# A change to a kernel

A Trainium2 kernel in raw Bass. Each change is traced through the code before it is run; then its result is given, and at the end why.

## The inputs

From the reference program:

~~~python
D_MODEL = 1024
BATCH = 1
SEQ = 2048
DEPTH = 1
DEC_BATCH = 1
DEC_SEQ = 64
PAST_LEN = 512
CHUNK = 64
Q_BLOCK = 128
MIX_WIDTH = D_MODEL
GLA_WIDTH = MIX_WIDTH // 2
GLA_HEADS = 4
GLA_DV = GLA_WIDTH // GLA_HEADS
GLA_DK = GLA_DV // 2
GLA_KEY = GLA_HEADS * GLA_DK
GATE_RANK = 16
GATE_NORM = 16.0
SB_WIDTH = MIX_WIDTH - GLA_WIDTH
SB_HEADS = 8
SB_HD = SB_WIDTH // SB_HEADS
D_FF = 4 * D_MODEL
EPS = 1e-6
SPLITS = (GLA_KEY, GLA_KEY, GLA_WIDTH, GLA_WIDTH, GATE_RANK, SB_WIDTH, SB_WIDTH, SB_WIDTH)
IN_COLS = sum(SPLITS)
SPLIT_IDX = [int(i) for i in np.cumsum(SPLITS)[:-1]]
kernel_name = 'gla_stickbreaking_hybrid_stream_step'
_drawn_inputs = setup_inputs
def setup_inputs(seed: int = 0) -> dict:
    key = jax.random.key(seed)
    ks = jax.random.split(key, 20)
    f32 = jnp.float32
    nrm = lambda k, s, sc: jax.random.normal(k, s, f32) * sc
    return {
        'x_prompt': nrm(ks[0], (BATCH, SEQ, D_MODEL), 1.0),
        'x_sample': nrm(ks[1], (DEC_BATCH, DEC_SEQ, D_MODEL), 1.0),
        'cache_sb_k': nrm(ks[2], (DEPTH, DEC_BATCH, PAST_LEN, SB_HEADS, SB_HD), 1.0),
        'cache_sb_v': nrm(ks[3], (DEPTH, DEC_BATCH, PAST_LEN, SB_HEADS, SB_HD), 1.0),
        'state_gla': nrm(ks[4], (DEPTH, DEC_BATCH, GLA_HEADS, GLA_DK, GLA_DV), 0.5),
        'norm1_g': 1.0 + nrm(ks[5], (DEPTH, D_MODEL), 0.02),
        'w_in': nrm(ks[6], (DEPTH, D_MODEL, IN_COLS), D_MODEL ** -0.5),
        'w_a2': nrm(ks[7], (DEPTH, GATE_RANK, GLA_KEY), GATE_RANK ** -0.5),
        'b_a2': nrm(ks[8], (DEPTH, GLA_KEY), 0.1),
        'q_norm_g': 1.0 + nrm(ks[9], (DEPTH, SB_HD), 0.02),
        'k_norm_g': 1.0 + nrm(ks[10], (DEPTH, SB_HD), 0.02),
        'gla_norm_g': 1.0 + nrm(ks[11], (DEPTH, GLA_DV), 0.02),
        'w_out': nrm(ks[12], (DEPTH, MIX_WIDTH, D_MODEL), MIX_WIDTH ** -0.5),
        'norm2_g': 1.0 + nrm(ks[13], (DEPTH, D_MODEL), 0.02),
        'w_up': nrm(ks[14], (DEPTH, D_MODEL, D_FF), D_MODEL ** -0.5),
        'w_down': nrm(ks[15], (DEPTH, D_FF, D_MODEL), D_FF ** -0.5),
    }
def setup_inputs(seed=0):
    import zlib
    import numpy as np
    out = dict(_drawn_inputs(seed))
    spreads = {}
    factors = {'q_norm_g': 52.858, 'gla_norm_g': 6.638, 'norm2_g': 3.265}
    for name, (base, spread) in spreads.items():
        noise = np.random.default_rng([zlib.crc32(name.encode()), seed]).standard_normal(out[name].shape)
        drawn = base * np.exp(spread * noise) if base else spread * noise
        out[name] = __import__('jax').numpy.asarray(drawn.astype(out[name].dtype))
    for name, factor in factors.items():
        out[name] = (out[name] * factor).astype(out[name].dtype)
    return out
~~~

## The kernel

This version passes the check below. Parts that the changes do not touch are left out, as marked.

~~~python
from collections import namedtuple
from contextlib import ExitStack
import concourse.bass as bass
from concourse import mybir
F32 = mybir.dt.float32
F32R = mybir.dt.float32r
ALU = mybir.AluOpType
ACT = mybir.ActivationFunctionType
AX = mybir.AxisListType
P = 128
D = 1024
KC = D // P
SEQ, DEC, PAST = 2048, 64, 512
TILES = SEQ // P + 1
ROWS = TILES * P
KEYS = SEQ + PAST + P
NEW_KEY_COL = SEQ + PAST
GLA_HEADS, DK, DV = 4, 64, 128
SB_HEADS, HD = 8, 64
# ... lines 20 to 27 left out
G_QK, G_V, G_GATE, SB_Q, SB_K, SB_V = range(6)
# ... lines 29 to 35 left out
ROWS_BEFORE = [sum(NTS[:b]) for b in range(NB + 1)]
NC = PAST // P
PAIRS = KC // 2
W_RING = 5
SLOT = 3 * KC * 227.0
LAST = TILES - 1
# ... lines 42 to 44 left out
Use = namedtuple("Use", "at key by")
class Pool:
# ... lines 47 to 51 left out
        done = self.ctx.__exit__(*a)
# ... lines 53 to 56 left out
    def sb(self, name, shape, dt=F32):
        return self.ctx.enter_context(self.nc.sbuf_tensor(f"{self.tag}_{name}", shape, dt))
    def ps(self, name, shape, dt=F32):
        return self.ctx.enter_context(self.nc.psum_tensor(f"{self.tag}_{name}", shape, dt))
    def sem(self, name):
        self.semaphores.append(self.nc.alloc_semaphore(f"{self.tag}_{name}"))
        return self.semaphores[-1]
    def sems(self, name, n):
        return [self.sem(f"{name}{i}") for i in range(n)]
    def block(self):
        return self.ctx.enter_context(self.nc.Block())
def raw(ap):
    return ap.bitcast(F32)
# ... lines 70 to 91 left out
        self.index = {u.key: k for k, u in enumerate(self.uses)}
        self.counts = {by: [sum(u.by == by for u in self.uses[:k + 1]) for k in range(len(self.uses))] for by in "AD"}
    def full(self, *key):
        return self.index[key] + 1
    def freed(self, *key):
        k = self.index[key]
        return self.counts[self.uses[k].by][k]
    def bank(self, *key):
        return self.index[key] % self.banks
    def at(self, *key):
        return self.uses[self.index[key]].at
# ... lines 103 to 105 left out
class Front:
    def __init__(self):
# ... lines 108 to 118 stand in the diff
            for j in range(NTS[b]):
# ... lines 120 to 125 left out
                tt += [Use(at + a, ("x", b, j, a), "D") for a in range(2)]
                tt.append(Use(self.end(b, G_V, j) + 40, ("la", b, j, 0), "D"))
# ... lines 128 to 134 stand in the diff
        for b in range(NB):
# ... lines 136 to 143 left out
    def start(self, b, g, j):
        return self.number[b, g, j] * SLOT
# ... lines 146 to 152 stand in the diff
        q, i = m // PAIRS, m % PAIRS
        if q == 0:
# ... lines 155 to 162 stand in the diff
    with Pool(nc, "fr") as m:
        idt = m.sb("idt", [P, P])
        gb = m.sb("gb", [P, D])
# ... lines 166 to 173 left out
        wh = m.sb("wh", [P, W_RING, 2, 512], F32R)
# ... lines 175 to 181 left out
        ss8 = m.sb("ss8", [P, 2, SB_HEADS])
# ... lines 183 to 190 stand in the diff
        ae = m.sb("ae", [P, P], F32R)
# ... lines 192 to 214 left out
        pj = m.ps("pj", [P, 4, 512])
        tt = m.ps("tt", [P, 2, 512])
# ... lines 217 to 219 left out
        s_wa, s_wah, s_wal = m.sem("wa"), m.sem("wah"), m.sem("wal")
        s_wr, s_wh, s_wl, s_wf = m.sems("wr", 2), m.sem("wh"), m.sem("wl"), m.sem("wf")
        s_pj, s_pja, s_pjd = m.sem("pj"), m.sem("pja"), m.sem("pjd")
# ... lines 223 to 231 stand in the diff
        s_lh, s_ll, s_kx, s_qx, s_qb, s_ke = [m.sem(n) for n in ("lh", "ll", "kx", "qx", "qb", "ke")]
        s_lv, s_as, s_st, s_si, s_so = [m.sem(n) for n in ("lv", "as", "st", "si", "so")]
        s_on, s_ss, s_ms, s_r, s_nm, s_sgg, s_mo, s_md = [m.sem(n) for n in ("on", "ss", "ms", "r", "nm", "sgg", "mo", "md")]
        block = m.block()
        def free(eng, ring, key, by_act, by_dve):
            by = ring.before(*key)
            if by is not None:
                eng.wait_ge(by_act if by[0] == "A" else by_dve, by[1])
        def slot_done(eng, s):
            eng.wait_ge(s_pj, plan.pj.full(*s))
# ... lines 242 to 247 stand in the diff
        @block.sync
        def _(sp):
# ... lines 250 to 276 left out
            def w_loads():
                for k in range(NW):
# ... lines 279 to 282 left out
                    g = q % NG
# ... lines 284 to 294 stand in the diff
                    sp.wait_ge(s_ttd, plan.tt.freed("la", b, j, 0))
                    sp.dma_start(rows(la, t), ld[:, t % 2]).then_inc(s_la[t % 2], 16)
            def kept_stores():
                for s, q in plan.kept.items():
# ... lines 299 to 305 stand in the diff
                    else:
# ... lines 307 to 331 stand in the diff
                    p = t % 2
# ... lines 333 to 345 left out
            def gate_loads():
                for t, (b, j) in enumerate(tiles):
                    yield plan.gla(t, 0.25)
                    kept_done(sp, (b, G_GATE, j))
                    if t:
                        sp.wait_ge(s_mo, t)
                    sp.dma_start(sg[:], rows(sgate, t)).then_inc(s_sg, 16)
            def mix_stores():
                for t in range(TILES):
                    yield plan.gla(t, 1.17)
                    sp.wait_ge(s_mo, t + 1)
                    sp.dma_start(rows(mix, t), on[:]).then_inc(s_md, 16)
            def states():
# ... lines 359 to 364 left out
                sp.dma_start(ns, state_in.rearrange("(a b) k v -> (b k) a v", b=2)).then_inc(s_si, 16)
                yield plan.gla(LAST, 1.0)
# ... lines 367 to 378 stand in the diff
        def _(pe):
# ... lines 380 to 403 left out
            def pieces():
                for use in plan.tt.uses:
# ... lines 406 to 409 left out
                    if kind == "x":
# ... lines 411 to 413 left out
                        for c in range(4):
# ... lines 415 to 423 stand in the diff
                            pe.wait_ge(s_wal, 1)
                        pe.wait_ge(s_ttd, plan.tt.freed("x", b, NTS[b] - 1 if a else (NTS[b] - 1) // 2, 1))
# ... lines 426 to 503 left out
        def _(act):
            act.preload_act_table_set("natural_log_exp_and_others")
            def constants():
                yield -70e3
                act.wait_ge(s_wa, 16)
                act.activation(wah[:, 0:KC * RANK], war, ACT.Copy).then_inc(s_wah, 1)
                yield 9000.0
                act.wait_ge(s_cl, 16 * (3 + GLA_HEADS))
                act.activation(am[:], ones[:, 0:DCOLS], ACT.Copy).then_inc(s_am, 1)
                act.activation(ae[:], ones[:, DCOLS:DCOLS + P], ACT.Copy).then_inc(s_am, 1)
# ... lines 514 to 524 left out
            def high_halves():
                for t, (b, j) in enumerate(tiles):
                    for a in range(2):
                        yield plan.tt.at("x", b, j, a) + 500
                        if a == 0 and b and j < NTS[b - 1]:
                            slot_done(act, (b - 1, NG - 1, j))
                        act.wait_ge(s_tt, plan.tt.full("x", b, j, a))
                        act.activation(xh[:, 4 * a:4 * a + 4, j * P:(j + 1) * P],
                                       tt[:, plan.tt.bank("x", b, j, a)].rearrange("p (c k) -> p c k", k=P), ACT.Copy).then_inc(s_xh, 1)
            def splits():
                for k in range(NW):
                    yield plan.split(k)
                    act.wait_ge(s_wr[k % 2], 16 * (k // 2 + 1))
                    if k >= W_RING:
                        pair_done(k - W_RING)
                    act.activation(wh[:, k % W_RING], wr[:, k % 2], ACT.Copy).then_inc(s_wh, 1)
# ... lines 541 to 564 left out
            def evacuations():
                for n, s in enumerate(plan.slots):
                    b, g, j = s
# ... lines 568 to 574 stand in the diff
                        act.activation(tmp[:, r % 2], bank, ACT.Square).then_inc(s_qs, 1)
                    elif g == G_GATE:
# ... lines 577 to 589 left out
                    else:
                        q = plan.kept[s]
# ... lines 592 to 617 stand in the diff
                    if t:
# ... lines 619 to 639 left out
            def gla_rows():
                for t in range(TILES):
# ... lines 642 to 650 left out
                    if t:
                        act.wait_ge(s_ss, 4 * t)
# ... lines 653 to 659 stand in the diff
# ... lines 660 to 662 left out
            def alr_halves():
                yield -69e3
                dve.wait_ge(s_wah, 1)
                dve.wait_ge(s_cs, 3)
                dve.tensor_tensor(wal[:, 0:KC * RANK], war, raw(wah[:, 0:KC * RANK]), ALU.subtract).then_inc(s_wal, 1)
            def norms():
                for t, (b, j) in enumerate(tiles):
                    yield x_at(t) - 3500
                    dve.wait_ge(s_rx, t + 1)
                    dve.scalar_tensor_tensor(out=xb[:, t % 3], in0=xb[:, t % 3], scalar=ssx[:, t % 3, 2:3], in1=gb[:],
                                             op0=ALU.mult, op1=ALU.mult).then_inc(s_xn, 1)
# ... lines 674 to 683 left out
            def rests():
                for k in range(NW):
                    yield plan.split(k) + 100
                    dve.wait_ge(s_wh, k + 1)
                    dve.tensor_tensor(wl[:, k % W_RING], wr[:, k % 2], raw(wh[:, k % W_RING]), ALU.subtract).then_inc(s_wl, 1)
# ... lines 689 to 699 left out
            def log_a():
                for t, (b, j) in enumerate(tiles):
                    yield plan.tt.at("la", b, j, 0) + 2500
                    dve.wait_ge(s_ae, 3 * t + 3)
                    if t >= 2:
                        dve.wait_ge(s_la[t % 2], 16 * (t // 2))
                    dve.scalar_tensor_tensor(out=ld[:, t % 2], in0=tt[:, plan.tt.bank("la", b, j, 0), 0:256], scalar=0.0, in1=lt[:, t % 2],
                                             op0=ALU.min, op1=ALU.subtract).then_inc(s_ttd, 1)
            def gates():
                for b in range(NB):
                    for j in range(NTS[b]):
                        s = b, G_GATE, j
                        q = plan.kept[s]
                        yield plan.end(*s) + 2200
                        dve.wait_ge(s_ge, 3 * (ROWS_BEFORE[b] + j) + 3)
# ... lines 715 to 722 stand in the diff
                        dve.wait_ge(s_qp, r - 1)
# ... lines 724 to 735 stand in the diff
                        kd[c % 2] += 1
                    dve.tensor_tensor(nq[:, c % 2].rearrange("p (h d) -> p h d", d=HD),
# ... lines 738 to 748 stand in the diff
                    dve.wait_ge(s_gpa, plan.gp.freed(f"pd{a}1", t))
# ... lines 750 to 813 left out
            def normed():
                for t in range(TILES):
                    yield plan.gla(t, 1.06)
# ... lines 817 to 823 stand in the diff
        def _(pool):
# ... lines 825 to 829 left out
            def constants():
                yield 3000.0
                pool.wait_ge(s_cg, 64)
                pool.tensor_scalar(g64[:, 0], g64[:, 0], HD ** -0.5, 1.0, ALU.mult, ALU.mult).then_inc(s_cs, 1)
                pool.wait_ge(s_cs, 4)
            def inverse_rms():
                for t in range(TILES):
# ... lines 837 to 840 left out
                    if t >= 3:
# ... lines 842 to 858 stand in the diff
                    o = nq[:, c % 2].rearrange("p (h d) -> p h d", d=HD)
                    g = s[1] - SB_Q
# ... lines 861 to 894 left out
MTS = [2, 4, 4, 4, 3]
MB = len(MTS)
# ... lines 897 to 899 left out
PROMPT = MTS[:-1] + [MTS[-1] - 1]
TOKENS = [n * P for n in MTS[:-1]] + [PROMPT[-1] * P + DEC]
FG = 256
FC = FG // P
NFG = D_FF // FG
OG = D // FG
# ... lines 906 to 908 left out
NK = SEQ // P
# ... lines 910 to 912 left out
    jobs = []
# ... lines 914 to 918 left out
    units = []
    for k, job in enumerate(jobs):
# ... lines 921 to 945 left out
        for part in range(1, len(up_banks(b, 0))):
# ... lines 947 to 974 left out
        self.use, self.start, self.end = {}, [], []
        self.u_end, self.d_end = [], []
        at = 0.0
        def bank(key, cost):
            self.use[key] = len(self.end)
            self.start.append(at)
            self.end.append(at + cost)
            return at + cost
        for kind, b, g, j in dense_order():
# ... lines 984 to 1010 left out
        first = [self.start[self.use["mix", b, 0, 0]] for b in range(MB)]
        last = [self.end[self.use["mix", b, 1 if b else MTS[0] - 1, 1]] for b in range(MB)]
        self.region = [(-100e3, 0.0)] + [(last[b], first[b + 1]) for b in range(MB - 1)]
    def full(self, *key):
        return self.use[key] + 1
# ... lines 1016 to 1019 left out
def weave(plan, ranges, streams, parts):
    for b in range(MB):
        lo, hi = plan.region[b]
        first, n = ranges[b]
        slots = n + 5
        for i in range(slots):
            s = i - 1
            def unit(k):
                return first + s - k if 0 <= s - k < n else None
            for k, part in enumerate(parts):
# ... lines 1030 to 1036 stand in the diff
    NU = len(units)
# ... lines 1038 to 1041 left out
    tiles_done = [sum(un.last for un in units[:k]) for k in range(NU + 1)]
    followed = [sum(not un.last for un in units[:k]) for k in range(NU + 1)]
    job_first = [min(k for k, un in enumerate(units) if un.job == q) for q in range(len(jobs))]
    job_last = [max(k for k, un in enumerate(units) if un.job == q) for q in range(len(jobs))]
# ... lines 1046 to 1052 stand in the diff
        dmr = m.sb("dmr", [P, P], F32R)
        gb = m.sb("gb", [P, D])
        half_pow = m.sb("half_pow", [P, 1])
# ... lines 1056 to 1067 stand in the diff
        xl = m.sb("xl", [P, KC, W], F32R)
# ... lines 1069 to 1077 left out
        th = m.sb("th", [P, 2, FC, W], F32R)
# ... lines 1079 to 1089 stand in the diff
        s_mg, s_x, s_yo = m.sems("mg", 2), m.sems("x", MT), m.sems("yo", MT)
        block = m.block()
# ... lines 1092 to 1096 left out
        def outs_done(b):
            return tiles_done[ranges[b][0] + ranges[b][1]]
# ... lines 1099 to 1106 left out
        def _(sp):
# ... lines 1108 to 1121 left out
            def load_v(k):
                job, p = jobs[k], k % 2
# ... lines 1124 to 1136 stand in the diff
                        i = b * UGENS + k
# ... lines 1138 to 1208 left out
        def _(pe):
# ... lines 1210 to 1236 left out
            def values(u):
# ... lines 1238 to 1240 left out
                if u == job_first[un.job]:
                    pe.wait_ge(s_v[p], v_need[un.job])
# ... lines 1243 to 1252 stand in the diff
                    pe.wait_ge(s_fd, k - BANKS + 1)
# ... lines 1254 to 1385 left out
        def _(act):
# ... lines 1387 to 1398 left out
            def softplus(u):
                n = units[u].n * P
                act.wait_ge(s_ab, u + 1)
                act.activation(a[:, u % 2, 0:n], a[:, u % 2, 0:n], ACT.Exp, scale=-1.0).then_inc(s_ex, 1)
                act.wait_ge(s_ex, u + 1)
                act.activation(a[:, u % 2, 0:n], a[:, u % 2, 0:n], ACT.Ln, bias=1.0).then_inc(s_ln, 1)
            def weights(u):
# ... lines 1406 to 1420 stand in the diff
                    act.wait_ge(s_ur, 16 * (i + 1))
# ... lines 1422 to 1471 left out
            def part0(u):
# ... lines 1473 to 1483 stand in the diff
        @block.vector
        def _(dve):
# ... lines 1486 to 1502 left out
            def scan(u):
# ... lines 1504 to 1509 left out
                if not un.last:
                    ins.then_inc(s_ss, 1)
# ... lines 1512 to 1523 stand in the diff
                    if kind in ("mix", "hid"):
# ... lines 1525 to 1565 left out
            def sums():
                for b in range(MB):
                    for gg in range(NFG):
                        for j in range(MTS[b]):
                            for n in range(2):
                                k = plan.use["down", b, gg, j, n]
                                yield plan.end[k]
                                dve.wait_ge(s_full, k + 1)
                                dve.wait_ge(s_fd, plan.full("down", b, gg - 1, j, n) if gg else plan.full("out", b, OG - 1, j))
# ... lines 1575 to 1586 stand in the diff
        @block.gpsimd
# ... lines 1588 to 1616 left out
    cols, masks = [], []
    for half in LEVELS:
        block = t // (2 * half) * (2 * half)
# ... lines 1620 to 1626 left out
    end = same & (j > t)
    return [np.ascontiguousarray(a, np.float32) for a in (np.concatenate(cols, 1), end, np.concatenate(masks, 1))]
def layer(nc, x, ck, cv, state_in, norm1, w_in, w_a2, b_a2, qg, kg, gla_g, w_out, norm2, w_up, w_down,
          ident, diag_mask, sum_mats, end_mat, score_mask, y, new_k, new_v, new_state):
    def scratch(name, *shape):
# ... lines 1632 to 1643 stand in the diff
    from concourse import mybir as _mybir
# ... lines 1645 to 1651 left out
    sum_mats, end_mat, score_mask = gla_constants(_np)
# ... lines 1653 to 1658 left out
    args = [nc.dram_tensor(name, a.shape, _mybir.dt.from_np(a.dtype), kind="ExternalInput").ap() for name, a in arrays.items()]
    outs = {"y": (SEQ + DEC, D), "new_k": (SEQ + DEC, 512), "new_v": (SEQ + DEC, 512), "new_state": (2, GLA_HEADS, DK, DV)}
    for name, shape in outs.items():
        args.append(nc.dram_tensor(f"out_{name}", shape, F32, kind="ExternalOutput").ap())
# ... lines 1663 to 1669 left out
~~~

## The check

Each version is built for the chip and then run in the instruction-level simulator with its race detector on. The run must end, and the outputs must be finite and agree with the reference within bounds. A version can fail by a data race, a semaphore race, a deadlock, NaN or inf, wrong values, a read of memory that it has not written, or a refusal by the build. The simulator fills memory that was never written with NaN and refuses most reads of bytes that still belong to an earlier tile.

## Change 1, to the kernel above

~~~diff
--- before.py
+++ after.py
@@ -108,11 +108,11 @@
         self.slots = [(b, g, j) for b in range(NB) for g in range(NG) for j in range(NTS[b])]
         self.number = {s: n for n, s in enumerate(self.slots)}
         self.end_all = len(self.slots) * SLOT
-        self.items = [("c", t) for t in range(NC)] + [s for s in self.slots if s[1] in (SB_Q, SB_K)]
+        self.items = [(kind, t) for t in range(NC) for kind in "cw"] + [s for s in self.slots if s[1] in (SB_Q, SB_K)]
         self.item = {s: c for c, s in enumerate(self.items)}
         kept = [s for s in self.slots if s[1] not in (SB_Q, SB_K)]
         self.kept = {s: q for q, s in enumerate(kept)}
-        by = {G_GATE: "D", SB_Q: "D", SB_K: "D"}
+        by = {G_GATE: "D", SB_Q: "D", SB_K: "D", SB_V: "D"}
         self.pj = Ring(4, [Use(self.start(*s), s, by.get(s[1], "A")) for s in self.slots])
         tt = []
         for b in range(NB):
@@ -128,7 +128,8 @@
             for a in range(2):
                 tt.append(Use(self.end(b, 0, 2 + a) + 60, ("alr", b, 0, a), "D"))
         for s in self.items:
-            tt += [Use(self.item_at(s) + 11000 + a, ("t", self.item[s], 0, a), "A") for a in range(2)]
+            if s[0] != "w":
+                tt.append(Use(self.item_at(s) + 8200, ("t", self.item[s], 0, 0), "D"))
         self.tt = Ring(2, tt)
         self.p0, self.T = [], []
         first = [self.start(b, G_GATE, 1) for b in range(NB)] + [self.end_all]
@@ -146,7 +147,7 @@
     def end(self, b, g, j):
         return self.start(b, g, j) + SLOT
     def item_at(self, s):
-        return self.end(0, G_V, 3) + s[1] * SLOT - 9000 if s[0] == "c" else self.end(*s)
+        return self.end(0, G_V, 3) + s[1] * SLOT + (SLOT / 2 if s[0] == "w" else 0) - 6000 if s[0] in ("c", "w") else self.end(*s)
     def gla(self, t, x):
         return self.p0[t] + x * self.T[t]
     def split(self, m):
@@ -155,8 +156,8 @@
             return -36e3 + 100 * i
         n = self.number[q // NG, q % NG, 0] - 1
         return n * SLOT + i * SLOT / PAIRS + 50 if i else n * SLOT - 2000
-def phase_front(nc, x, cache_k, norm_g, w_in, w_a2, b_a2, qg, kg, ident, gla_g, state_in, sum_mats, end_mat, score_mask,
-                qT, kT, new_k, new_v, gqk, gv, sgate, la, mix, new_state):
+def phase_front(nc, x, cache_k, cache_v, norm_g, w_in, w_a2, b_a2, qg, kg, ident, gla_g, state_in, sum_mats, end_mat, score_mask,
+                qT, kT, vs, new_k, new_v, gqk, gv, sgate, la, mix, new_state):
     plan = Front()
     tiles = [(b, j) for b in range(NB) for j in range(NTS[b])]
     NW = NB * NG * PAIRS
@@ -183,8 +184,9 @@
         ms8 = m.sb("ms8", [P, 2, SB_HEADS])
         r8 = m.sb("r8", [P, 2, SB_HEADS])
         nq = m.sb("nq", [P, 2, 512])
-        stk = m.sb("stk", [P, 2, SB_HEADS, 2, HD], F32R)
-        stT = m.sb("stT", [P, 2, SB_HEADS, P], F32R)
+        vst = m.sb("vst", [P, 2, SB_HEADS, 2, HD], F32R)
+        sth = m.sb("sth", [P, 2, 4, P], F32R)
+        stl = m.sb("stl", [P, 2, 4, P], F32R)
         ng = m.sb("ng", [P, 2, 512])
         ge = m.sb("ge", [P, 2, 512])
         am = m.sb("am", [P, DCOLS], F32R)
@@ -223,9 +225,11 @@
         s_tt, s_tta, s_ttd = m.sem("tt"), m.sem("tta"), m.sem("ttd")
         s_gp, s_gpa, s_gpd = m.sem("gp"), m.sem("gpa"), m.sem("gpd")
         s_ae, s_la = m.sem("ae"), m.sems("la", 2)
-        s_qs, s_qr, s_qp, s_qq, s_qg, s_qh, s_ql = [m.sem(n) for n in ("qs", "qr", "qp", "qq", "qg", "qh", "ql")]
-        s_ck = m.sems("ck", NC)
-        s_kd, s_sd, s_ngd = m.sems("kd", 2), m.sems("sd", 2), m.sems("ngd", 2)
+        s_qs, s_qr, s_qp, s_qq, s_qg, s_qh = [m.sem(n) for n in ("qs", "qr", "qp", "qq", "qg", "qh")]
+        s_ck = m.sems("ck", 2 * NC)
+        NI = 2 * NC
+        s_kd, s_sd, s_ngd, s_vd = m.sems("kd", 2), m.sems("sd", 2), m.sems("ngd", 2), m.sems("vd", 2)
+        s_vc, s_vh, s_vl = m.sem("vc"), m.sem("vh"), m.sem("vl")
         s_ge = m.sem("ge")
         s_am, s_sp = m.sem("am"), m.sem("sp")
         s_qk, s_lat, s_v, s_sg = m.sems("qk", 2), m.sems("lat", 2), m.sems("v", 2), m.sem("sg")
@@ -242,6 +246,14 @@
         def kept_done(eng, s):
             q = plan.kept[s]
             eng.wait_ge(s_ngd[q % 2], 16 * (q // 2 + 1))
+        columns = [c for c, s in enumerate(plan.items) if s[0] != "w"]
+        def item_buffer(c):
+            return columns.index(c) % 2
+        def consumed(eng, c):
+            if plan.items[c][0] == "w":
+                eng.wait_ge(s_vl, plan.items[c][1] + 1)
+            else:
+                eng.wait_ge(s_tt, plan.tt.full("t", c, 0, 0))
         def x_at(t):
             b, j = tiles[t]
             return plan.tt.at("x", b, j, 0)
@@ -284,11 +296,12 @@
                     sp.dma_start(wr[:, k % 2], w_in[i * 2 * P:(i + 1) * 2 * P, GROUP_COLS[g]:GROUP_COLS[g] + 512]
                                  .rearrange("(c p) n -> p c n", p=P)).then_inc(s_wr[k % 2], 16)
             def cache_loads():
-                for t in range(NC):
-                    yield plan.item_at(("c", t)) - 5000
-                    if t >= 2:
-                        sp.wait_ge(s_ql, t - 1)
-                    sp.dma_start(nq[:, t % 2], cache_k[t * P:(t + 1) * P].rearrange("p h d -> p (h d)")).then_inc(s_ck[t], 16)
+                for c, (kind, t) in enumerate(plan.items[:NI]):
+                    yield max(plan.item_at((kind, t)) - 4000, plan.item_at(plan.items[c - 2]) + (8900 if kind == "c" else 1300) if c >= 2 else 0.0)
+                    if c >= 2:
+                        consumed(sp, c - 2)
+                    src = cache_k[t * P:(t + 1) * P].rearrange("p h d -> p (h d)") if kind == "c" else cache_v[t * P:(t + 1) * P]
+                    sp.dma_start(nq[:, c % 2], src).then_inc(s_ck[c], 16)
             def log_a_stores():
                 for t, (b, j) in enumerate(tiles):
                     yield plan.tt.at("la", b, j, 0) + 3500
@@ -299,7 +312,10 @@
                     b, g, j = s
                     t = ROWS_BEFORE[b] + j
                     yield plan.end(*s) + (3500 if g == G_GATE else 1200)
-                    sp.wait_ge(s_pjd if g == G_GATE else s_pja, plan.pj.freed(*s))
+                    if g == SB_V:
+                        sp.wait_ge(s_vc, t + 1)
+                    else:
+                        sp.wait_ge(s_pjd if g == G_GATE else s_pja, plan.pj.freed(*s))
                     if g == SB_V:
                         n = DEC if t == LAST else P
                         sp.dma_start(new_v[t * P:t * P + n, :], ng[0:n, q % 2]).then_inc(s_ngd[q % 2], 16)
@@ -307,25 +323,42 @@
                         sp.dma_start(rows((gqk, gv, sgate)[g], t), ng[:, q % 2]).then_inc(s_ngd[q % 2], 16)
             def key_stores():
                 for s in plan.items:
-                    if s[1] == SB_K and s[0] != "c":
+                    if s[1] == SB_K and s[0] not in ("c", "w"):
                         b, g, j = s
                         c = plan.item[s]
                         t = ROWS_BEFORE[b] + j
                         n = DEC if t == LAST else P
                         yield plan.end(*s) + 6700
-                        sp.wait_ge(s_qg, c - NC + 1)
+                        sp.wait_ge(s_qg, c - NI + 1)
                         sp.dma_start(new_k[t * P:t * P + n, :], nq[0:n, c % 2]).then_inc(s_kd[c % 2], 16)
             def transposed_stores():
                 for c, s in enumerate(plan.items):
-                    yield plan.tt.at("t", c, 0, 1) + 2500
-                    sp.wait_ge(s_tta, plan.tt.freed("t", c, 0, 1))
+                    if s[0] == "w":
+                        continue
+                    yield plan.tt.at("t", c, 0, 0) + 2600
+                    sp.wait_ge(s_ttd, plan.tt.freed("t", c, 0, 0))
                     if s[0] == "c":
                         dst = kT[:, :, SEQ + s[1] * P:SEQ + (s[1] + 1) * P]
                     else:
                         t = ROWS_BEFORE[s[0]] + s[2]
                         col = NEW_KEY_COL if s[1] == SB_K and t == LAST else t * P
                         dst = (qT if s[1] == SB_Q else kT)[:, :, col:col + P]
-                    sp.dma_start(dst.rearrange("h p k -> p h k"), raw(stT[:, c % 2])).then_inc(s_sd[c % 2], 16)
+                    dst = dst.rearrange("(a e) (i p) k -> e i p a k", e=2, i=2)
+                    for e in range(2):
+                        for i, part in enumerate((sth, stl)):
+                            sp.dma_start(dst[e, i], raw(part[64 * e:64 * e + 64, item_buffer(c)])).then_inc(s_sd[item_buffer(c)], 16)
+            def split_value_stores():
+                for k in range(NC + TILES):
+                    if k < NC:
+                        yield plan.item_at(("w", k)) + 3000
+                        sp.wait_ge(s_vl, k + 1)
+                        at = SEQ + k * P
+                    else:
+                        b, j = tiles[k - NC]
+                        yield plan.end(b, SB_V, j) + 2600
+                        sp.wait_ge(s_pjd, plan.pj.freed(b, SB_V, j))
+                        at = NEW_KEY_COL if k - NC == LAST else (k - NC) * P
+                    sp.dma_start(vs[at:at + P], raw(vst[:, k % 2])).then_inc(s_vd[k % 2], 16)
             def gla_loads():
                 for t, (b, j) in enumerate(tiles):
                     yield plan.p0[t] - 9000
@@ -367,12 +400,12 @@
                 sp.wait_ge(s_st, 4 * LAST + 2)
                 sp.dma_start(new_state[1].rearrange("(a b) k v -> (b k) a v", b=2), st[:, LAST % 2, 1]).then_inc(s_so, 16)
             Streams(x_loads(), constants(), w_loads(), cache_loads(), log_a_stores(), kept_stores(), key_stores(),
-                    transposed_stores(), gla_loads(), gate_loads(), mix_stores(), states()).to(1e12)
-            for s, n in ((s_la, TILES), (s_sd, len(plan.items)), (s_ngd, len(plan.kept)), (s_kd, TILES)):
+                    transposed_stores(), split_value_stores(), gla_loads(), gate_loads(), mix_stores(), states()).to(1e12)
+            for s, n, per in ((s_la, TILES, 16), (s_sd, len(columns), 64), (s_ngd, len(plan.kept), 16), (s_vd, NC + TILES, 16)):
                 for q in range(2):
-                    if s is s_kd:
-                        n = sum(i[1] == SB_K and i[0] != "c" and plan.item[i] % 2 == q for i in plan.items) * 2 + q - 1
-                    sp.wait_ge(s[q], 16 * ((n + 1 - q) // 2))
+                    sp.wait_ge(s[q], per * ((n + 1 - q) // 2))
+            for q in range(2):
+                sp.wait_ge(s_kd[q], 16 * sum(s[1] == SB_K and s[0] != "c" and s[0] != "w" and c % 2 == q for c, s in enumerate(plan.items)))
             sp.wait_ge(s_md, 16 * TILES)
             sp.wait_ge(s_so, 32)
         @block.tensor
@@ -415,9 +448,12 @@
                             k = 4 * a + c
                             mm = pe.transpose(bank[:, c * P:(c + 1) * P], xb[:, t % 3, k * P:(k + 1) * P], idt[:])
                     elif kind == "t":
-                        pe.wait_ge(s_ql, b + 1)
+                        if b < NI:
+                            pe.wait_ge(s_ck[b], 16)
+                        else:
+                            pe.wait_ge(s_qg, b - NI + 1)
                         for h in range(4):
-                            mm = pe.transpose(bank[:, h * P:(h + 1) * P], raw(stk[:, b % 2, 4 * a + h]).rearrange("p a d -> p (a d)"), idt[:])
+                            mm = pe.transpose(bank[:, h * P:(h + 1) * P], nq[:, b % 2, h * P:(h + 1) * P], idt[:])
                     elif kind == "alr":
                         half = NTS[b] * P // 2
                         if b == 0 and a == 0:
@@ -568,7 +604,7 @@
                     bank = pj[:, n % 4]
                     yield plan.end(*s) + 1
                     if g in (SB_Q, SB_K):
-                        r = plan.item[s] - NC
+                        r = plan.item[s] - NI
                         slot_done(act, s)
                         if r >= 2:
                             act.wait_ge(s_qr, r - 1)
@@ -592,26 +628,27 @@
                         if q >= 2:
                             act.wait_ge(s_ngd[q % 2], 16 * (q // 2))
                         slot_done(act, s)
-                        act.activation(ng[:, q % 2], bank, ACT.Copy).then_inc(s_pja, 1)
-            def item_halves():
-                for c, s in enumerate(plan.items):
-                    yield plan.item_at(s) + 6800
-                    if s[0] == "c":
-                        act.wait_ge(s_ck[c], 16)
-                    else:
-                        act.wait_ge(s_qg, c - NC + 1)
-                    if c >= 2:
-                        act.wait_ge(s_tt, plan.tt.full("t", c - 2, 0, 1))
-                    act.activation(stk[:, c % 2, :, 0, :], nq[:, c % 2].rearrange("p (h d) -> p h d", d=HD), ACT.Copy).then_inc(s_qh, 1)
+                        act.activation(ng[:, q % 2], bank, ACT.Copy).then_inc(s_vc if g == SB_V else s_pja, 1)
+                        if g == SB_V:
+                            k = NC + ROWS_BEFORE[b] + j
+                            yield plan.end(*s) + 700
+                            act.wait_ge(s_vd[k % 2], 16 * (k // 2))
+                            act.activation(vst[:, k % 2, :, 0, :], bank.rearrange("p (h d) -> p h d", d=HD), ACT.Copy).then_inc(s_vh, 1)
+            def cache_value_halves():
+                for t in range(NC):
+                    c = 2 * t + 1
+                    yield plan.item_at(("w", t)) + 500
+                    act.wait_ge(s_ck[c], 16)
+                    if t >= 2:
+                        act.wait_ge(s_vd[t % 2], 16 * (t // 2))
+                    act.activation(vst[:, t % 2, :, 0, :], nq[:, c % 2].rearrange("p (h d) -> p h d", d=HD), ACT.Copy).then_inc(s_vh, 1)
             def item_columns():
-                for c, s in enumerate(plan.items):
-                    for a in range(2):
-                        yield plan.tt.at("t", c, 0, a) + 900
-                        if a == 0 and c >= 2:
-                            act.wait_ge(s_sd[c % 2], 16 * (c // 2))
-                        act.wait_ge(s_tt, plan.tt.full("t", c, 0, a))
-                        act.activation(stT[:, c % 2, 4 * a:4 * a + 4, :],
-                                       tt[:, plan.tt.bank("t", c, 0, a)].rearrange("p (h k) -> p h k", k=P), ACT.Copy).then_inc(s_tta, 1)
+                for n, c in enumerate(columns):
+                    yield plan.tt.at("t", c, 0, 0) + 900
+                    if n >= 2:
+                        act.wait_ge(s_sd[n % 2], 64 * (n // 2))
+                    act.wait_ge(s_tt, plan.tt.full("t", c, 0, 0))
+                    act.activation(sth[:, n % 2], tt[:, plan.tt.bank("t", c, 0, 0)].rearrange("p (h k) -> p h k", k=P), ACT.Copy).then_inc(s_qh, 1)
             def gla_columns():
                 for t in range(TILES):
                     yield plan.gla(t, 0.01)
@@ -653,7 +690,7 @@
                         act.wait_ge(s_ms, t)
                     for hd in range(GLA_HEADS):
                         act.activation(junk[:, hd], on[:, hd * DV:(hd + 1) * DV], ACT.Square, accum_out=ss4[:, hd:hd + 1]).then_inc(s_ss, 1)
-            Streams(constants(), squares(), high_halves(), splits(), softplus(), evacuations(), item_halves(), item_columns(),
+            Streams(constants(), squares(), high_halves(), splits(), softplus(), evacuations(), cache_value_halves(), item_columns(),
                     gla_columns(), decays(), gla_rows()).to(1e12)
         @block.vector
         def _(dve):
@@ -715,8 +752,8 @@
                         dve.wait_ge(s_ngd[q % 2], 16 * (q // 2))
                         dve.tensor_tensor(ng[:, q % 2], pj[:, plan.pj.bank(*s)], ge[:, j % 2], ALU.mult).then_inc(s_pjd, 1)
             def item_sums():
-                for s in plan.items[NC:]:
-                    r = plan.item[s] - NC
+                for s in plan.items[NI:]:
+                    r = plan.item[s] - NI
                     yield plan.end(*s) + 800
                     dve.wait_ge(s_qs, r + 1)
                     if r >= 2:
@@ -724,12 +761,12 @@
                     dve.tensor_reduce(ss8[:, r % 2], tmp[:, r % 2].rearrange("p (h d) -> p h d", d=HD), AX.X, ALU.add).then_inc(s_qr, 1)
             def item_scales():
                 kd = [0, 0]
-                for s in plan.items[NC:]:
+                for s in plan.items[NI:]:
                     c = plan.item[s]
-                    r = c - NC
+                    r = c - NI
                     yield plan.end(*s) + 4300
                     dve.wait_ge(s_qq, r + 1)
-                    dve.wait_ge(s_qh, c - 1)
+                    consumed(dve, c - 2)
                     if kd[c % 2]:
                         dve.wait_ge(s_kd[c % 2], 16 * kd[c % 2])
                     if s[1] == SB_K:
@@ -738,11 +775,23 @@
                                       pj[:, plan.pj.bank(*s)].rearrange("p (h d) -> p h d", d=HD),
                                       r8[:, r % 2].unsqueeze(2).to_broadcast([P, SB_HEADS, HD]), ALU.mult).then_inc(s_pjd, 1)
             def item_rests():
-                for c, s in enumerate(plan.items):
-                    yield plan.item_at(s) + 7600
-                    dve.wait_ge(s_qh, c + 1)
-                    dve.tensor_tensor(stk[:, c % 2, :, 1, :], nq[:, c % 2].rearrange("p (h d) -> p h d", d=HD),
-                                      raw(stk[:, c % 2, :, 0, :]), ALU.subtract).then_inc(s_ql, 1)
+                for n, c in enumerate(columns):
+                    yield plan.tt.at("t", c, 0, 0) + 1700
+                    dve.wait_ge(s_qh, n + 1)
+                    dve.tensor_tensor(stl[:, n % 2], tt[:, plan.tt.bank("t", c, 0, 0)].rearrange("p (h k) -> p h k", k=P),
+                                      raw(sth[:, n % 2]), ALU.subtract).then_inc(s_ttd, 1)
+            def value_rests():
+                for k in range(NC + TILES):
+                    if k < NC:
+                        yield plan.item_at(("w", k)) + 1200
+                        src, done = nq[:, 1], s_vl
+                    else:
+                        b, j = tiles[k - NC]
+                        yield plan.end(b, SB_V, j) + 1500
+                        src, done = pj[:, plan.pj.bank(b, SB_V, j)], s_pjd
+                    dve.wait_ge(s_vh, k + 1)
+                    dve.tensor_tensor(vst[:, k % 2, :, 1, :], src.rearrange("p (h d) -> p h d", d=HD), raw(vst[:, k % 2, :, 0, :]),
+                                      ALU.subtract).then_inc(done, 1)
             def products(a, x):
                 for t in range(TILES):
                     yield plan.gla(t, x)
@@ -817,7 +866,7 @@
                     dve.wait_ge(s_r, t + 1)
                     o = on[:].rearrange("p (h d) -> p h d", d=DV)
                     dve.tensor_tensor(o, o, r4[:].unsqueeze(2).to_broadcast([P, GLA_HEADS, DV]), ALU.mult).then_inc(s_nm, 1)
-            Streams(alr_halves(), norms(), low_halves(), rests(), ranks(), log_a(), gates(), item_sums(), item_scales(), item_rests(),
+            Streams(alr_halves(), norms(), low_halves(), rests(), ranks(), log_a(), gates(), item_sums(), item_scales(), item_rests(), value_rests(),
                     products(0, 0.20), products(1, 0.55), end_keys(), masked(), new_states(), level_sums(0, 0.60), level_sums(1, 0.76),
                     normed()).to(1e12)
         @block.gpsimd
@@ -842,17 +891,17 @@
                         pool.wait_ge(s_xn, t - 2)
                     pool.tensor_tensor(ssx[:, t % 3, 2:3], ssx[:, t % 3, 1:2], half_pow[:, 0:1], ALU.pow).then_inc(s_rx, 1)
             def item_powers():
-                for s in plan.items[NC:]:
-                    r = plan.item[s] - NC
+                for s in plan.items[NI:]:
+                    r = plan.item[s] - NI
                     yield plan.end(*s) + 1600
                     pool.wait_ge(s_qr, r + 1)
                     pool.tensor_scalar(ms8[:, r % 2], ss8[:, r % 2], 1.0 / HD, EPS, ALU.mult, ALU.add).then_inc(s_qp, 1)
                     pool.wait_ge(s_qp, r + 1)
                     if r >= 2:
-                        pool.wait_ge(s_pjd, plan.pj.freed(*plan.items[NC + r - 2]))
+                        pool.wait_ge(s_pjd, plan.pj.freed(*plan.items[NI + r - 2]))
                     pool.tensor_tensor(r8[:, r % 2], ms8[:, r % 2], half_pow[:], ALU.pow).then_inc(s_qq, 1)
             def item_gains():
-                for s in plan.items[NC:]:
+                for s in plan.items[NI:]:
                     c = plan.item[s]
                     yield plan.end(*s) + 5200
                     pool.wait_ge(s_pjd, plan.pj.freed(*s))
@@ -1030,7 +1079,7 @@
                 part(unit)
                 streams.to(lo + (hi - lo) * (i + (k + 1) / len(parts)) / slots - 1.0)
     streams.to(plan.total + 1e9)
-def phase_stream(nc, qT, kT, new_v, cache_v, ident, diag_mask, mix, x, w_out, norm_g, w_up, w_down, y):
+def phase_stream(nc, qT, kT, vs, ident, diag_mask, mix, x, w_out, norm_g, w_up, w_down, y):
     plan = Plan()
     jobs = attention_jobs()
     units = attention_units(jobs)
@@ -1046,7 +1095,7 @@
     kq_need, v_need = [], []
     for k, job in enumerate(jobs):
         kq_need.append((kq_need[k - 2] if k >= 2 else 0) + 80 * len(job.heads))
-        v_need.append((v_need[k - 2] if k >= 2 else 0) + (64 if job.sample else 16))
+        v_need.append((v_need[k - 2] if k >= 2 else 0) + 16 * len(job.heads))
     with Pool(nc, "st") as m:
         idt = m.sb("idt", [P, P])
         idr = m.sb("idr", [P, P], F32R)
@@ -1056,12 +1105,13 @@
         kt = m.sb("kt", [P, 2, NK * P], F32R)
         qh = m.sb("qh", [P, 2, max(PROMPT) * P], F32R)
         ql = m.sb("ql", [P, 2, max(PROMPT) * P], F32R)
-        v = m.sb("v", [P, 2, NK, HD])
+        v = m.sb("v", [P, 2, NK, 2, HD], F32R)
         a = m.sb("a", [P, 2, 512])
         dm = a[:, 0, 0:P]
         g = m.sb("g", [P, 2, 512])
         ssum = m.sb("ssum", [P, 1])
-        wt = m.sb("wt", [P, 3, 512])
+        wth = m.sb("wth", [P, 3, 512], F32R)
+        wtl = m.sb("wtl", [P, 3, 512], F32R)
         ms = m.sb("ms", [P, MT, 512])
         mg = m.sb("mg", [P, 2, 512])
         xh = m.sb("xh", [P, KC, W], F32R)
@@ -1079,11 +1129,11 @@
         tl = m.sb("tl", [P, 2, FC, W], F32R)
         z = m.ps("z", [P, 2, 512])
         tp = m.ps("tp", [P, 512])
-        po = m.ps("po", [P, 512])
+        po = m.ps("po", [P, 2, 2 * HD])
         dp = m.ps("dp", [P, BANKS, 512])
         names = ("c", "cr", "cs", "z", "ab", "ex", "ln", "sp", "ss", "gt", "sc", "w", "tr", "wt", "pv", "of")
         s_c, s_cr, s_cs, s_z, s_ab, s_ex, s_ln, s_sp, s_ss, s_gt, s_sc, s_w, s_tr, s_wt, s_pv, s_of = [m.sem(n) for n in names]
-        s_gb = m.sem("gb")
+        s_gb, s_wh, s_oc = m.sem("gb"), m.sem("wh"), m.sem("oc")
         s_kq, s_v = m.sems("kq", 2), m.sems("v", 2)
         names = ("full", "fd", "hi", "ur", "uh", "ul", "dr", "dh", "dl", "rl", "th", "sr", "sq", "msq", "rs", "hn")
         (s_full, s_fd, s_hi, s_ur, s_uh, s_ul, s_dr, s_dh, s_dl, s_rl, s_th, s_sr, s_sq, s_msq, s_rs, s_hn) = [m.sem(n) for n in names]
@@ -1124,13 +1174,9 @@
                 if k >= 2:
                     sp.wait_ge(s_pv, job_last[k - 2] + 1)
                 for e, h in enumerate(job.heads):
-                    cols = slice(h * HD, (h + 1) * HD)
-                    if job.sample:
-                        at = e * job.keys
-                        sp.dma_start(v[:, p, at:at + PAST // P], cache_v[:, cols].rearrange("(t p) c -> p t c", p=P)).then_inc(s_v[p], 16)
-                        sp.dma_start(v[0:DEC, p, at + PAST // P], new_v[SEQ:SEQ + DEC, cols]).then_inc(s_v[p], 16)
-                    else:
-                        sp.dma_start(v[:, p, 0:job.keys], new_v[0:job.keys * P, cols].rearrange("(t p) c -> p t c", p=P)).then_inc(s_v[p], 16)
+                    at = e * job.keys
+                    row = SEQ if job.sample else 0
+                    sp.dma_start(raw(v[:, p, at:at + job.keys]), vs[row:row + job.keys * P, h].rearrange("(t p) i d -> p t i d", p=P)).then_inc(s_v[p], 16)
             def up_loads():
                 for b in range(MB):
                     for k in range(UGENS):
@@ -1243,10 +1289,11 @@
                 if un.first and tt >= 1:
                     pe.wait_ge(s_of, tt)
                 pe.wait_ge(s_wt, u + 1)
+                out = po[:, tt % 2]
                 for c in range(un.n):
-                    mm = pe.matmul(po[:, tt % 2 * HD:(tt % 2 + 1) * HD], wt[:, u % 3, c * P:(c + 1) * P],
-                                   v[:, p, un.e * jobs[un.job].keys + un.lo + c],
-                                   start=(un.first and c == 0), stop=(un.last and c == un.n - 1))
+                    tile = v[:, p, un.e * jobs[un.job].keys + un.lo + c]
+                    pe.matmul(out, wth[:, u % 3, c * P:(c + 1) * P], tile.rearrange("p i d -> p (i d)"), start=(un.first and c == 0), stop=False)
+                    mm = pe.matmul(out[:, 0:HD], wtl[:, u % 3, c * P:(c + 1) * P], tile[:, 0], start=False, stop=(un.last and c == un.n - 1))
                 mm.then_inc(s_pv, 1)
             def free(k):
                 if k >= BANKS:
@@ -1406,15 +1453,12 @@
                 n = units[u].n * P
                 act.wait_ge(s_sc, u + 1)
                 act.activation(g[:, u % 2, 0:n], g[:, u % 2, 0:n], ACT.Exp, scale=-1.0).then_inc(s_w, 1)
-            def output(u):
-                un = units[u]
-                if un.last:
-                    tt = tiles_done[u]
-                    b = jobs[un.job].block
-                    act.wait_ge(s_pv, u + 1)
-                    if b and tt == outs_done(b - 1):
-                        act.wait_ge(s_full, plan.full("mix", b - 1, MTS[b - 1] - 1, 1))
-                    act.activation(ms[:, un.tile, un.h * HD:(un.h + 1) * HD], po[:, tt % 2 * HD:(tt % 2 + 1) * HD], ACT.Copy).then_inc(s_of, 1)
+            def transposed_high(u):
+                n = units[u].n * P
+                act.wait_ge(s_tr, u + 1)
+                if u >= 3:
+                    act.wait_ge(s_pv, u - 2)
+                act.activation(wth[:, u % 3, 0:n], tp[:, 0:n], ACT.Copy).then_inc(s_wh, 1)
             def up_splits():
                 for i in range(MB * UGENS):
                     yield gen_start(plan.u_end, i)
@@ -1473,11 +1517,11 @@
                 if u(0) is not None:
                     softplus(u(0))
             def part1(u):
+                if u(2) is not None:
+                    transposed_high(u(2))
                 if u(1) is not None:
                     weights(u(1))
             def part2(u):
-                if u(3) is not None:
-                    output(u(3))
                 if u(-1) is not None:
                     absolute(u(-1))
             weave(plan, ranges, Streams(hidden(), high_halves(), squares(), up_splits(), down_splits()), (part0, part1, part2))
@@ -1512,12 +1556,22 @@
                     dve.wait_ge(s_ss, followed[u] + 1)
                     ins = dve.tensor_tensor(ssum[:], g[:, u % 2, 0:1], z[:, u % 2, 0:1], ALU.add)
                 ins.then_inc(s_sc, 1)
-            def transposed(u):
+            def transposed_low(u):
                 n = units[u].n * P
-                dve.wait_ge(s_tr, u + 1)
-                if u >= 3:
-                    dve.wait_ge(s_pv, u - 2)
-                dve.tensor_copy(wt[:, u % 3, 0:n], tp[:, 0:n]).then_inc(s_wt, 1)
+                dve.wait_ge(s_wh, u + 1)
+                dve.tensor_tensor(wtl[:, u % 3, 0:n], tp[:, 0:n], raw(wth[:, u % 3, 0:n]), ALU.subtract).then_inc(s_wt, 1)
+            def output(u):
+                un = units[u]
+                if un.last:
+                    tt = tiles_done[u]
+                    b = jobs[un.job].block
+                    dve.wait_ge(s_pv, u + 1)
+                    if b and tt == outs_done(b - 1):
+                        dve.wait_ge(s_full, plan.full("mix", b - 1, MTS[b - 1] - 1, 1))
+                    dst = ms[:, un.tile, un.h * HD:(un.h + 1) * HD]
+                    dve.tensor_copy(dst, po[:, tt % 2, HD:2 * HD]).then_inc(s_oc, 1)
+                    dve.wait_ge(s_oc, tt + 1)
+                    dve.tensor_tensor(dst, dst, po[:, tt % 2, 0:HD], ALU.add).then_inc(s_of, 1)
             def low_halves():
                 n = 0
                 for kind, b, _, j in dense_order():
@@ -1575,12 +1629,15 @@
                                 part = ya[:, j, n * 512:(n + 1) * 512]
                                 dve.tensor_tensor(part, part, dp[:, k % BANKS], ALU.add).then_inc(s_fd, 1)
             def part0(u):
-                if u(2) is not None:
-                    transposed(u(2))
+                pass
             def part1(u):
                 if u(0) is not None:
                     negated_softplus(u(0))
+                if u(2) is not None:
+                    transposed_low(u(2))
             def part2(u):
+                if u(3) is not None:
+                    output(u(3))
                 if u(0) is not None:
                     scan(u(0))
             weave(plan, ranges, Streams(low_halves(), residuals(), normed(), hidden(), sums()), (part0, part1, part2))
@@ -1632,12 +1689,13 @@
         return nc.dram_tensor(name, shape, F32, kind="Internal").ap()
     qT = scratch("q_t", SB_HEADS, P, ROWS)
     kT = scratch("k_t", SB_HEADS, P, KEYS)
+    vs = scratch("v_s", KEYS, SB_HEADS, 2, HD)
     gqk, gv = scratch("gla_qk", ROWS, 512), scratch("gla_v", ROWS, 512)
     sgate, la = scratch("gate", ROWS, 512), scratch("log_a", ROWS, 256)
     mix = scratch("mix", ROWS, 512)
-    phase_front(nc, x, ck, norm1, w_in, w_a2, b_a2, qg, kg, ident, gla_g, state_in, sum_mats, end_mat, score_mask,
-                qT, kT, new_k, new_v, gqk, gv, sgate, la, mix, new_state)
-    phase_stream(nc, qT, kT, new_v, cv, ident, diag_mask, mix, x, w_out, norm2, w_up, w_down, y)
+    phase_front(nc, x, ck, cv, norm1, w_in, w_a2, b_a2, qg, kg, ident, gla_g, state_in, sum_mats, end_mat, score_mask,
+                qT, kT, vs, new_k, new_v, gqk, gv, sgate, la, mix, new_state)
+    phase_stream(nc, qT, kT, vs, ident, diag_mask, mix, x, w_out, norm2, w_up, w_down, y)
 def kernel(**inputs):
     import numpy as _np
     import concourse.bacc as _bacc
~~~

### Trace

1. Diff in order.
   - Items gain ("w",t), SB_V moves to "D" in the pj ring, and "t" uses shrink to one per column item, by "D".
   - stk and stT become vst, sth and stl. s_ql goes; s_vc, s_vh, s_vl and s_vd arrive; s_ck doubles.
   - `consumed` and `item_buffer` are new. Cache loads alternate K and V, transposed stores become four DMAs, and vs stores are new.
   - PE transposes nq directly. ACT makes sth and the vst high half; DVE makes stl and the vst low half.
   - Stream phase: v holds two halves, wt splits into wth and wtl, po becomes [P,2,128], and the output moves from ACT to DVE.
   - DRAM vs replaces new_v and cache_v as the value source.

2. Item numbering. c0=("c",0), c1=("w",0), ..., c6=("c",3), c7=("w",3), NI=8, c8 is the first SB_Q slot. V tiles sit at odd c, so `src = nq[:, 1]` matches `nq[:, c % 2]`. Columns are 0,2,4,6,8,9,..., and `item_buffer` gives n%2, the index used by `sth[:, n % 2]`.

3. Does anyone overwrite nq early? Load c2 waits on `consumed(0)`, the PE transpose. Load c3 waits s_vl>=1, the DVE read, which itself follows the ACT read through s_vh. `item_scales` for c8 waits on transpose 6, and c9 waits s_vl>=4. A later c waits on transpose c-2, plus s_kd for key stores. Each reader is covered.

4. Layout of qT and kT. Transpose h covers nq columns 128h..128h+127, so partitions 0-63 hold head 2h and 64-127 hold head 2h+1. The store uses `"(a e) (i p) k -> e i p a k"`, so slice e, i takes `part[64*e:64*e+64]` as [64,4,128] into rows i*64+p of head 2a+e. That is high rows then low rows, as the old `p a d` transpose gave. Four DMAs give 64 per use: `64 * (n // 2)` and the final `per` of 64 agree.

5. pj ring. The "D" count needs DVE to release in slot order. SLOT = 24*227 = 5448. Releases come at end+4300 for Q and K, end+1500 for V, and end+2200 for gates in the printed yield. K's last release precedes the next V's by 5448-2800 = 2648, so order holds. On "A", V increments s_vc, not s_pja, matching the counts. The bank is freed only after DVE reads it, behind s_vh; the earlier ACT copy to ng is ahead in ACT's strict FIFO.

6. tt ring on "D". Could DVE increment s_ttd out of ring order? la is at 40 past a slot boundary, released at 2540. An item's "t" is at 8200-5448 = 2752, released at 4452; a cache "t" is at 2200, released at 3900. Neither crosses the next la at 5448+2540. The x positions and the low-half delay are left out, so their order against t cannot be settled here.

7. vst. For k=4 (first slot V), ACT waits `s_vd[0] >= 32`, after stores k=0 and 2. For k=20, s_vd[0]>=160 means ten stores, k=0..18. The store waits s_vl or s_pjd, both after the low half. s_vh order is cache first: w3's high half is at E0+3*5448-2776 (E0 the end of slot (0,G_V,3)), well before block 0's SB_V group.

8. Deadlock in the cache schedule? ACT for w1 runs at E0+2672 and needs load c3, which SP issues after c2 at E0+2900, behind the PE transpose of c0 at E0+2200. That transpose needs a tt bank whose DVE release, if la's, is at E0-2908, before DVE's w1 work at E0+3372. The exact softplus lines are left out; the printed times run forwards. The w2 trip shifts by one slot: PE at 7648, ACT at 8120, SP at 8348. No printed cycle.

9. vs. 21 stores cover cache rows 2048..2559, sixteen prompt tiles, and LAST at 2560..2687 = KEYS. The end waits on both s_vd semaphores precede the stream phase. Sample jobs read five tiles from SEQ, the order of the kT columns. Two heads (the old need of 64 was two heads by two DMAs by 16) use 10 of 16 tiles, and `16 * len(job.heads)` matches. All 128 rows of the last tile are now written, pads included; pad rows come from the same projection as the stored kT pads.

10. Value matmul. `out` is 128 columns: wth times [vh|vl], then wtl times vh added into columns 0:64. start clears the bank's written-bits, as the Trainium skill's PSUM page states for the whole bank, but tile tt+1 starts only after `s_of >= tt`, so no open group is cut. Columns 64:128 accumulate with start=False. DVE sums the halves using one PSUM operand per instruction, and the copy-then-add is ordered by s_oc. The same s_of wait keeps PE from colliding with DVE's reads of the shared bank.

11. po is 1 KiB now. Could dp move off a bank boundary? The Tile summary speaks of disjoint bank ranges from the bump allocator; raw alignment is not spelled out, so no failure is shown.

12. wth and wtl with u%3. ACT waits `s_pv >= u-2`, so values(u-3) has completed; DVE follows through s_wh. tp is read by ACT then DVE, and s_wt now fires after the later read.

13. Weave order. In slot s, DVE does transposed_low(s-2), then output(s-3), then scan(s). ACT does transposed_high(s-2) before weights(s-1). Unit s-3's s_wt came a slot earlier, so values(s-3) is reachable, and the s_of for its predecessor also came a slot earlier. No cycle appears. DVE now holds the `s_full` wait on mix: only the last few mix banks remain after a region starts, and the first output comes at the fifth slot or later.

14. Space. Front: stk 8192 + stT 8192 become vst 8192 + sth 4096 + stl 4096, unchanged. Stream: v grows 8192 bytes and the wt pair 6144, 14 KiB per partition. The total cannot be formed, as the weight buffers are left out.

15. Forecast: no printed line breaks. The riskiest new access is the reuse of nq by loads and scales, closed by `consumed`. The residual doubts are the 14 KiB and the hidden x release order. A pass is expected.

Verdict before the run: it passes the check (chance of passing: 72 in 100).

### Result

The version passed the check. It also gave the right result on a Trainium2 chip.

## Why change 1 passed

A near version deadlocked:

~~~text
DeadlockException: Deadlock detected!
simulate(): machine quiescent with 27 timeline(s) still parked — deadlock:
  core 0 I-135: parked on SemWait { wait: SyncWait { sync_type: semaphore, id: 125, ant_name: Some("fr_ttd"), wait_mode: sem_ge_imm, wait_value: Some(15), wait_reg: None }, receive_overhead_ns: 0 }
  core 0 I-1377: parked on SemWait { wait: SyncWait { sync_type: semaphore, id: 127, ant_name: Some("fr_gpa"), wait_mode: sem_ge_imm, wait_value: Some(1), wait_reg: None }, receive_overhead_ns: 29 }
[cut]
~~~

From that version to this one:

~~~diff
--- before.py
+++ after.py
@@ -298,5 +298,5 @@
             def cache_loads():
                 for c, (kind, t) in enumerate(plan.items[:NI]):
-                    yield max(plan.item_at((kind, t)) - 4000, plan.item_at(plan.items[c - 2]) + 8900 if c >= 2 else 0.0)
+                    yield max(plan.item_at((kind, t)) - 4000, plan.item_at(plan.items[c - 2]) + (8900 if kind == "c" else 1300) if c >= 2 else 0.0)
                     if c >= 2:
                         consumed(sp, c - 2)
~~~

The fragile place is SP's single queue. It carries both the load of cached V tile t into `nq` and, in `split_value_stores`, the wait `sp.wait_ge(s_vl, k + 1)` that needs that load. A load queued behind that wait never starts. The rule comes from the code's waits and yield times; `Streams` is not printed, but it appears to merge generators by yield time.

Let E0 be `plan.end(0, G_V, 3)`. Then `item_at(("w", 1))` is E0+2172, and its store wait falls at E0+5172. With `(8900 if kind == "c" else 1300)`, the V load's own time is E0-1828. It follows the second K load, so it goes out at about E0+2900, ahead of the wait.

The near version put 8900 on both kinds: E0-3276+8900 = E0+5624, behind the wait. SP does not get that far: it stops at E0+4800, where `transposed_stores` waits for `s_ttd` to reach 15. DVE's increment stands behind its w1 work, which needs ACT's half, and ACT waits on `s_ck[3]`, which only the unissued load can raise.

The message prints waits on `fr_ttd` and `fr_gpa` and cuts the rest; the `fr_ttd` wait for 15 is SP's own, and the `fr_gpa` wait is likely downstream. The 8900 is right for K, whose buffer is freed by a transpose at +8200. V is consumed at +1200.

The trace in hindsight. The forecast was right, and step 8 came nearest: its cache times recompute correctly (E0+2672, E0+2900, 7648, 8120, 8348). It compared the load with ACT, PE and DVE, but never with the `s_vl` wait in SP's own queue, at E0+5172 for tile 1. Nor did it compare the load with SP's `s_ttd` wait at E0+4800, which comes first and decides the case.

Step 10 is false in "tile tt+1 starts only after `s_of >= tt`": the code has tile tt wait for `s_of` to reach tt, so tile tt+1 waits for tt+1.

Steps 6, 8 and 14 leaned on left-out lines, and step 11 left the `dp` alignment open. The run settles for the simulator, and the right chip result supports, that the x release order, the space and the alignment hold.

To carry over. When one queue both issues a buffer's load and later waits on a result computed from it, compute both places in that queue's merged order for the first reused buffer. Do this for each kind of item separately when their consumers run at different offsets.
